# A change to a kernel

A Trainium2 kernel in Tile. Each change is traced through the code before it is run; then its result is given, and at the end why.

## The inputs

From the reference program:

~~~python
D_MODEL = 1024
BATCH = 1
SEQ = 256
DEPTH = 2
N_A_LAYERS = DEPTH // 2
N_B_LAYERS = DEPTH - N_A_LAYERS
D_FF = 2816
RMS_EPS = 1e-6
S5_GROUP = 16
S5_GROUPS = D_MODEL // S5_GROUP
S5_STATE = 64
S5_DT_MIN = 1e-3
S5_DT_MAX = 1e-1
N_HEADS = 8
HEAD_DIM = D_MODEL // N_HEADS
N_KV_HEADS = 2
KV_GROUP = N_HEADS // N_KV_HEADS
ROPE_DIM = HEAD_DIM // 4
ROPE_THETA = 500000.0
MOBA_BLOCK = 256
MOBA_TOPK = 3
Q_BLOCK = 64
NEG_INF = -1e30
kernel_name = "yoco_s5_moba_macaron"
_drawn_inputs = setup_inputs
def setup_inputs(seed: int = 0) -> dict:
    key = jax.random.key(seed)
    ks = jax.random.split(key, 24)
    f32 = jnp.float32
    def nrm(k, shape, scale):
        return jax.random.normal(k, shape, f32) * scale
    x = jax.random.normal(ks[0], (BATCH, SEQ, D_MODEL), f32)
    norm_g = 1.0 + nrm(ks[1], (DEPTH, 3, D_MODEL), 0.02)
    ffn_w_in = nrm(ks[2], (DEPTH, 2, D_MODEL, 2 * D_FF), D_MODEL ** -0.5)
    ffn_w_out = nrm(ks[3], (DEPTH, 2, D_FF, D_MODEL), D_FF ** -0.5)
    n_idx = jnp.arange(S5_STATE, dtype=f32)
    s5_a_re = -0.5 + nrm(ks[4], (N_A_LAYERS, S5_GROUPS, S5_STATE), 0.01)
    s5_a_im = jnp.pi * n_idx + nrm(ks[5], (N_A_LAYERS, S5_GROUPS, S5_STATE), 0.01)
    s5_log_step = jax.random.uniform(ks[6], (N_A_LAYERS, S5_GROUPS), f32,
                                     float(np.log(S5_DT_MIN)), float(np.log(S5_DT_MAX)))
    b_scale = (2.0 * S5_GROUP) ** -0.5
    s5_b_re = nrm(ks[7], (N_A_LAYERS, S5_GROUPS, S5_STATE, S5_GROUP), b_scale)
    s5_b_im = nrm(ks[8], (N_A_LAYERS, S5_GROUPS, S5_STATE, S5_GROUP), b_scale)
    c_scale = S5_STATE ** -0.5
    s5_c_re = nrm(ks[9], (N_A_LAYERS, S5_GROUPS, S5_GROUP, S5_STATE), c_scale)
    s5_c_im = nrm(ks[10], (N_A_LAYERS, S5_GROUPS, S5_GROUP, S5_STATE), c_scale)
    s5_d = nrm(ks[11], (N_A_LAYERS, D_MODEL), 1.0)
    s5_w_glu = nrm(ks[12], (N_A_LAYERS, D_MODEL, 2 * D_MODEL), D_MODEL ** -0.5)
    kv_norm_g = 1.0 + nrm(ks[13], (D_MODEL,), 0.02)
    w_k = nrm(ks[14], (D_MODEL, N_KV_HEADS * HEAD_DIM), D_MODEL ** -0.5)
    w_v = nrm(ks[15], (D_MODEL, N_KV_HEADS * HEAD_DIM), D_MODEL ** -0.5)
    w_q = nrm(ks[16], (N_B_LAYERS, D_MODEL, N_HEADS * HEAD_DIM), D_MODEL ** -0.5)
    w_o = nrm(ks[17], (N_B_LAYERS, N_HEADS * HEAD_DIM, D_MODEL), (N_HEADS * HEAD_DIM) ** -0.5)
    final_g = 1.0 + nrm(ks[18], (D_MODEL,), 0.02)
    return {"x": x, "norm_g": norm_g, "ffn_w_in": ffn_w_in, "ffn_w_out": ffn_w_out,
            "s5_a_re": s5_a_re, "s5_a_im": s5_a_im, "s5_log_step": s5_log_step,
            "s5_b_re": s5_b_re, "s5_b_im": s5_b_im, "s5_c_re": s5_c_re, "s5_c_im": s5_c_im,
            "s5_d": s5_d, "s5_w_glu": s5_w_glu, "kv_norm_g": kv_norm_g, "w_k": w_k, "w_v": w_v,
            "w_q": w_q, "w_o": w_o, "final_g": final_g}
def setup_inputs(seed=0):
    import zlib
    import numpy as np
    out = dict(_drawn_inputs(seed))
    spreads = {}
    factors = {'norm_g': 3.075,
     's5_a_re': 8.0,
     's5_b_re': 2.789,
     's5_b_im': 2.718,
     's5_c_re': 2.807,
     's5_c_im': 2.772,
     'kv_norm_g': 8.0,
     'final_g': 2.909}
    for name, (base, spread) in spreads.items():
        noise = np.random.default_rng([zlib.crc32(name.encode()), seed]).standard_normal(out[name].shape)
        drawn = base * np.exp(spread * noise) if base else spread * noise
        out[name] = __import__('jax').numpy.asarray(drawn.astype(out[name].dtype))
    for name, factor in factors.items():
        out[name] = (out[name] * factor).astype(out[name].dtype)
    return out
~~~

## The kernel

This version passes the check below. Parts that the changes do not touch are left out, as marked.

~~~python
import math
from contextlib import ExitStack
import numpy as np
import concourse.bass as bass
import concourse.tile as tile
from concourse import mybir
from concourse._compat import with_exitstack
F32 = mybir.dt.float32
F32R = mybir.dt.float32r
I32 = mybir.dt.int32
AF = mybir.ActivationFunctionType
ALU = mybir.AluOpType
AX = mybir.AxisListType
PE = mybir.EngineType.PE
SP = mybir.EngineType.SP
D = 1024
SEQ = 256
DFF = 2816
FC = 256
NCH = DFF // FC
DEFER = 3
EPS = 1e-6
G = 64
GC = 16
NST = 64
CL = 4
NJ = SEQ // CL
HEADS, HD, KVH, ROT = 8, 128, 2, 32
THETA = 500000.0
NEG = -1e30
GR = 1024
PARTS = (2, 2)
WARM = (20, 2, 2)
URGENT = 400
def ends(defer):
    return [(0, 0), (1, 0)] + [(n, q) for n in range(2) for q in range(1, defer)]
def granules(i):
    out = []
    def std(w, k0, cols):
        out.append(np.concatenate([w[(k0 + k) * 128:(k0 + k + 1) * 128, cols] for k in range(2)], axis=1))
    def wide(w, k, c):
        out.append(np.concatenate([w[k * 128:(k + 1) * 128, x] for x in c], axis=1))
    def ffn(w_in, w_out, defer=DEFER):
        def inp(c):
            g = np.concatenate([w_in[:, c * FC:(c + 1) * FC], w_in[:, DFF + c * FC:DFF + (c + 1) * FC]], axis=1)
            for k in range(4):
                std(g, 2 * k, slice(0, 512))
        inp(0)
        for c in range(NCH):
            if c + 1 < NCH:
                inp(c + 1)
            if c < NCH - defer:
                for k in range(2):
                    wide(w_out, 2 * c + k, [slice(0, 1024)])
        for n, q in ends(defer):
            std(w_out, 2 * (NCH - defer + q), slice(n * 512, n * 512 + 512))
    wi, wo = i["ffn_w_in"], i["ffn_w_out"]
    ffn(wi[0, 0], wo[0, 0], 2)
    glu = i["s5_w_glu"][0]
    for n in range(2):
        for k in range(8):
            wide(glu, k, [slice(n * 512, n * 512 + 512), slice(D + n * 512, D + n * 512 + 512)])
    ffn(wi[0, 1], wo[0, 1])
    kv = np.concatenate([i["w_k"], i["w_v"]], axis=1)
    for k in range(4):
        std(kv, 2 * k, slice(0, 512))
    ffn(wi[1, 0], wo[1, 0])
    for n in range(2):
        for k in range(4):
            std(i["w_q"][0], 2 * k, slice(n * 512, n * 512 + 512))
    for n, k in ((0, 0), (0, 1), (1, 0), (1, 1), (0, 2), (1, 2), (0, 3), (1, 3)):
        std(i["w_o"][0], 2 * k, slice(n * 512, n * 512 + 512))
    ffn(wi[1, 1], wo[1, 1], 2)
    return np.stack(out)
def layout(i):
    x = i["x"][0].reshape(NJ, CL, D).transpose(1, 0, 2).reshape(SEQ, D)
    a = {}
    a["w"] = granules(i)
    a["x"] = x.reshape(2, 128, D)
    a["xt"] = x.T.reshape(8, 128, SEQ).transpose(1, 0, 2)
    ng = i["norm_g"]
    gains = [ng[0, 0], ng[0, 2], ng[1, 0], ng[1, 1], ng[1, 2], i["kv_norm_g"]]
    a["ng"] = np.stack([g.reshape(8, 128).T for g in gains], axis=1)
    a["fg"] = i["final_g"]
    def per_row(v):
        v = v.reshape(32, 2, 1, GC)
        return np.broadcast_to(v, (32, 2, CL, GC)).reshape(32, 128).T
    a["sng"] = per_row(ng[0, 1])
    a["sd"] = per_row(i["s5_d"][0])
    def both(u, v):
        return np.concatenate([u, v], axis=0)
# ... lines 92 to 98 left out
    ident = np.eye(128, dtype=np.float32)
    sgn = np.where(np.arange(128) < 64, -1.0, 1.0).astype(np.float32)[:, None]
    row = np.arange(128)
    dmask = ((row % 64) // GC == CL - 1)[:, None] & ((row % GC)[:, None] == np.arange(GC)[None, :])
# ... lines 103 to 107 left out
    rope = rope.reshape(2, 128, 64).transpose(1, 0, 2).reshape(128, 128)
    a["cst"] = np.concatenate([ident, sgn, dmask.astype(np.float32), tri, rope], axis=1)
    return {k: np.ascontiguousarray(v, dtype=np.float32) for k, v in a.items()}
@with_exitstack
def yoco(ctx: ExitStack, tc: tile.TileContext, w, x, xt, ng, fg, sng, sd, sp, sb, sc, cst, out):
    nc = tc.nc
    PSUM = bass.MemoryType.PSUM
    const = ctx.enter_context(tc.tile_pool(name="const", bufs=1))
    small = ctx.enter_context(tc.tile_pool(name="small", bufs=2))
    ring = ctx.enter_context(tc.tile_pool(name="ring", bufs=4))
    xtp = ctx.enter_context(tc.tile_pool(name="xtp", bufs=1))
    psw = ctx.enter_context(tc.tile_pool(name="psw", bufs=4, space=PSUM))
    psa = ctx.enter_context(tc.tile_pool(name="psa", bufs=4, space=PSUM))
    dram = ctx.enter_context(tc.tile_pool(name="dram", bufs=1, space=bass.MemoryType.DRAM))
    def wbank(name):
        return psw.tile([128, 512], F32, tag="w", name=name)
    def abank(name):
        return psa.tile([128, 512], F32, tag="a", name=name)
    NG = w.shape[0]
    AHEAD = 3
    BG = 900
    got, state = {}, {"n": 0, "use": 0, "bg": None, "end": NG}
    def fetch():
        n = state["n"]
        if n >= NG:
            return
        state["n"] += 1
        raw = ring.tile([128, GR], F32, tag="raw", name="raw", bufs=3)
        hi = ring.tile([128, GR], F32R, tag="hi", name="hi")
        lo = ring.tile([128, GR], F32R, tag="lo", name="lo")
        step = 512 if n < 7 else GR
        for o in range(0, GR, step):
            s = slice(o, o + step)
            nc.sync.dma_start(raw[:, s], w[n][:, s])
            state["hi", n] = nc.scalar.activation(hi[:, s], raw[:, s], AF.Copy)
            state["lo", n] = nc.vector.tensor_tensor(lo[:, s], raw[:, s], hi[:, s].bitcast(F32), op=ALU.subtract)
        got[n] = (hi, lo)
    def take():
        n = state["use"]
        state["use"] += 1
        while state["n"] <= min(n + AHEAD, state["end"] - 1):
            fetch()
        if state["bg"] is not None:
            work = 0
            with tc.issue_after(state["lo", n + 1].ins), tc.issue_after(state["hi", n + 1].ins):
                while work < BG and (cost := next(state["bg"], None)) is not None:
                    work += cost
        return got.pop(n)
    spark = const.tile([128, 1], F32, name="spark")
    def table(func, after):
        nc.scalar.activation(spark[0:after.shape[0]], after, func, scale=0.0)
    def mm3(bank, lhs, rhs, first, last):
        lh, ll = lhs
        wh, wl = rhs
        nc.tensor.matmul(bank, lh, wh, start=first, stop=False)
        nc.tensor.matmul(bank, lh, wl, start=False, stop=False)
        nc.tensor.matmul(bank, ll, wh, start=False, stop=last)
    def std(lhs, banks, k0, first, last, mid=None):
        hi, lo = take()
        for t in range(2):
            for k in range(2):
                c = slice(k * 512, k * 512 + 512)
                mm3(banks[t], lhs(k0 + k, t), (hi[:, c], lo[:, c]), first and k == 0, last and k == 1)
            if t == 0 and mid is not None:
                mid()
    def wide(lhs, banks, k0, first, last, mid=None):
        hi, lo = take()
        for n in range(2):
            for t in range(2):
                c = slice(n * 512, n * 512 + 512)
                mm3(banks[n][t], lhs(k0, t), (hi[:, c], lo[:, c]), first, last)
            if n == 0 and mid is not None:
                mid()
    ctile = const.tile([128, 401], F32, name="ctile")
    nc.gpsimd.dma_start(ctile, cst)
    ident = ctile[:, 0:128]
    sgn = ctile[:, 128:129]
    sgn_n = const.tile([128, 1], F32, name="sgn_n")
    nc.gpsimd.tensor_scalar(sgn_n, sgn, -1.0, None, op0=ALU.mult)
    dmask = ctile[:, 129:145]
    tri = ctile[:, 145:273]
    rope = ctile[:, 273:401].rearrange("p (t f) -> p t f", t=2)
    ngt = const.tile([128, 6, 8], F32, name="ngt")
    xs = [[const.tile([128, 512], F32, name=f"x{t}{h}") for h in range(2)] for t in range(2)]
    xn = [[const.tile([128, 512], F32, name=f"y{t}{h}") for h in range(2)] for t in range(2)]
    def xt_tiles(h, v=None):
        p, v = (xtp, "") if v is None else (v, "k")
        return (p.tile([128, 4, SEQ], F32R, tag=f"xh{h}{v}", name=f"xh{h}{v}", bufs=1),
                p.tile([128, 4, SEQ], F32R, tag=f"xl{h}{v}", name=f"xl{h}{v}", bufs=1))
    def lhs_of(tiles):
        def lhs(k, t):
            a, b = tiles[k // 4]
            return a[:, k % 4, t * 128:t * 128 + 128], b[:, k % 4, t * 128:t * 128 + 128]
        return lhs
    def split_scaled(dst, blk, src, gain):
        h, l = dst
        nc.scalar.activation(h[:, blk, :], src, AF.Copy, scale=gain)
        nc.vector.scalar_tensor_tensor(l[:, blk, :], src, gain, h[:, blk, :].bitcast(F32),
                                       op0=ALU.mult, op1=ALU.subtract)
    def transposed(xx, h, versions, bank=wbank):
        dsts = [(xt_tiles(h, v), gi) for v, gi in versions]
        banks = []
        for bp in range(2):
            b = bank("xT")
            bv = b.rearrange("p (k t) -> p k t", k=2)
            for k in range(2):
                for t in range(2):
                    c = (2 * bp + k) * 128
                    nc.tensor.transpose(bv[:, k, t * 128:t * 128 + 128], xx[t][h][:, c:c + 128], ident)
            banks.append(bv)
        for dst, gi in dsts:
            for bp in range(2):
                for k in range(2):
                    blk = 2 * bp + k
                    with tc.high_priority(offset=URGENT if h else 0):
                        split_scaled(dst, blk, banks[bp][:, k, :], ngt[:, gi, 4 * h + blk:4 * h + blk + 1])
        return [d for d, _ in dsts]
    def sumsq_tile():
        return small.tile([128, 4], F32, tag="ss", name="ss")
    def sumsq(ss, xx, h, ts=(0, 1), urgent=False):
        with tc.high_priority(offset=URGENT if urgent else 0):
            for t in ts:
                junk = small.tile([128, 512], F32, tag="junk", name="junk", bufs=1)
                nc.scalar.activation(junk, xx[t][h], AF.Square, accum_out=ss[:, 2 * h + t:2 * h + t + 1])
    def rnorm_tile():
        return small.tile([128, 2], F32, tag="ry", name="ry")
    def rnorm(ss, urgent=False, out=None, ts=(0, 1)):
        y = rnorm_tile() if out is None else out
        w_ = small.tile([128, 2, 3], F32, tag="rw", name="rw")
# ... lines 237 to 252 left out
    def rnorm_root(m, out, urgent=False):
        w_ = small.tile([128, 2], F32, tag="rw2", name="rw2")
        with tc.high_priority(offset=URGENT if urgent else 0):
            nc.vector.reciprocal(w_[:, 0:1], m)
            nc.scalar.activation(w_[:, 1:2], w_[:, 0:1], AF.Sqrt, scale=-0.5)
            u = w_[:, 1:2]
            nc.vector.scalar_tensor_tensor(w_[:, 0:1], u, m, u, op0=ALU.mult, op1=ALU.mult)
            nc.vector.scalar_tensor_tensor(out, w_[:, 0:1], 1.5, u, op0=ALU.add, op1=ALU.mult)
    def ffn(pool, xx, lhs, r, head_mid, extra, tail_mid, tail, defer=DEFER, by_tile=False, late=False, then=None):
        acc = None
        gts = {}
        def chunk_in(c, mid_a=None, mid_b=None):
            banks = [wbank("pi") for _ in range(2)]
            for k in range(4):
                std(lhs, banks, 2 * k, k == 0, k == 3, mid=mid_a if k == 1 else None)
                if k == (2 if c == 1 and late else 1) and mid_b is not None:
                    mid_b()
            gs = []
            for t in range(2):
                sl = pool.tile([128, FC], F32, tag="sl", name="sl")
                g = pool.tile([128, FC], F32, tag=f"g{t}", name=f"g{t}")
# ... lines 274 to 282 left out
        def turn(c, gs):
            b = wbank("gT")
            bv = b.rearrange("p (k t) -> p k t", k=2)
            for k in range(2):
                for t in range(2):
                    nc.tensor.transpose(bv[:, k, t * 128:t * 128 + 128], gs[t][:, k * 128:k * 128 + 128], ident)
            gh = pool.tile([128, 2, SEQ], F32R, tag="gh", name="gh", bufs=(DEFER if by_tile else defer) + 2)
            gl = pool.tile([128, 2, SEQ], F32R, tag="gl", name="gl", bufs=(DEFER if by_tile else defer) + 2)
# ... lines 291 to 295 left out
        def glhs(k, t):
            gh, gl = gts[k // 2]
            return gh[:, k % 2, t * 128:t * 128 + 128], gl[:, k % 2, t * 128:t * 128 + 128]
        gs = chunk_in(0, mid_a=head_mid)
        for c in range(NCH):
# ... lines 301 to 307 left out
            if c < NCH - defer:
                if acc is None:
                    acc = [[abank("acc") for _ in range(2)] for _ in range(2)]
                for k in range(2):
                    wide(glhs, acc, 2 * c + k, c == 0 and k == 0, False)
            if nxt is not None:
                gs = nxt
        def add(t, n, bank=None, c=slice(0, 512)):
            with tc.high_priority(offset=URGENT):
                src = acc[n][t] if bank is None else bank
                state["add"] = nc.vector.scalar_tensor_tensor(xx[t][n][:, c], src[:, c], 0.5, xx[t][n][:, c],
                                                              op0=ALU.mult, op1=ALU.add)
        if by_tile:
            order = ends(defer)
            held = {}
            for t in range(2):
                for n, q in order:
                    if t == 0:
                        held[n, q] = take()
                    hi, lo = held[n, q]
                    final = (t, n, q) == (1, 1, defer - 1)
                    cols = 256 if final else 512
                    for o in range(0, 512, cols):
                        bank = wbank("end") if o else acc[n][t]
                        for k in range(2):
                            c = slice(k * 512 + o, k * 512 + o + cols)
                            mm3(bank[:, o:o + cols], glhs(2 * (NCH - defer + q) + k, t), (hi[:, c], lo[:, c]),
                                o > 0 and k == 0, q == defer - 1 and k == 1)
                        if q == defer - 1:
                            if o:
                                add(t, n, bank, slice(o, o + cols))
                            else:
                                add(t, n)
                            tail(t, n, slice(o, o + cols))
                    if t == 0 and (n, q) == order[0]:
                        turn(NCH - 1, last_gs)
                order = sorted(order)
            return
        for n, q in ends(defer):
            std(glhs, acc[n], 2 * (NCH - defer + q), False, q == defer - 1)
            if (n, q) == (0, 0):
                turn(NCH - 1, last_gs)
            if (n, q) == (1, defer - 2):
                tail_mid()
            if q == defer - 1:
                for t in range(2):
                    add(t, n)
                tail(n)
    with tc.manual_schedule(engines={PE, SP}):
        nc.vector.memset(spark, 0.0)
        table(AF.Silu, spark)
        nc.sync.dma_start(ngt, ng)
        xT = [xt_tiles(h) for h in range(2)]
        for i_ in range(4):
            raw = xn[i_ // 2][i_ % 2].rearrange("p (k t) -> p k t", k=2)
            nc.sync.dma_start(raw, xt[:, 2 * i_:2 * i_ + 2, :])
            for k in range(2):
                blk = 2 * i_ + k
                split_scaled(xT[blk // 4], blk % 4, raw[:, k, :], ngt[:, 0, blk:blk + 1])
            if i_ < 3:
                fetch()
        fetch()
        r = rnorm_tile()
        def first_norm():
            for h in range(2):
                for t in range(2):
                    nc.sync.dma_start(xs[t][h], x[t][:, 512 * h:512 * h + 512])
            ss = sumsq_tile()
            for h in range(2):
                sumsq(ss, xs, h)
            rnorm(ss, out=r)
        s5 = ExitStack()
        smat = s5.enter_context(tc.tile_pool(name="smat", bufs=1))
        Sm = smat.tile([128, 32, 128], F32, name="Sm")
        Tm = smat.tile([128, CL, 32 * GC], F32, name="Tm")
        Om = smat.tile([128, G, CL, GC], F32, name="Om")
        Ct = smat.tile([128, G, NJ], F32, name="Ct")
        St = smat.tile([128, G, NJ], F32, name="St")
        m4 = smat.tile([128, G], F32, name="m4")
        KN = xn[1][0].rearrange("p (g n) -> p g n", g=32)
        DD = xn[0][0].rearrange("p (g n) -> p g n", g=32)
        fp = ExitStack()
        fpool = fp.enter_context(tc.tile_pool(name="ffnA", bufs=2))
        bp_ = ExitStack()
        bpool = bp_.enter_context(tc.tile_pool(name="bld", bufs=1))
        KD = dram.tile([2, 7, GC, 512], F32, name="KD")
        V, Q = nc.vector, nc.gpsimd
        H = [slice(0, 64), slice(64, 128)]
        def s5_build():
            P = bpool.tile([128, 3, G], F32, name="P")
            Q.dma_start(P, sp)
            NGr = bpool.tile([128, 32], F32, name="NGr")
            Q.dma_start(NGr, sng)
            Dd = bpool.tile([128, 32], F32, name="Dd")
            Q.dma_start(Dd, sd)
            def load(tag, src, q):
                if q > 3:
                    return None
                t_ = bpool.tile([128, 2, 16, GC], F32, tag=tag, name=tag)
                Q.dma_start(t_, src[:, :, 16 * q:16 * q + 16, :])
                return t_
            inp = [load("B", sb, 0), load("C", sc, 0)]
            lr, li, ls = P[:, 0, :], P[:, 1, :], P[:, 2, :]
            free = [v[:, G * k:G * k + G] for v in (xn[0][1], xn[1][1]) for k in range(8)]
            n_ = [0]
            def new(dt=F32, keep=None):
                n_[0] += 1
                if isinstance(keep, str):
                    return free.pop() if free else bpool.tile([128, G], F32, name=f"k{n_[0]}")
                if keep is not None:
                    return keep
                return bpool.tile([128, G], dt, tag="pt", name=f"pt{n_[0]}", bufs=7)
            def tt(a, b, op, keep=None):
                o = new(keep=keep)
                (V if op == ALU.max else Q).tensor_tensor(o, a, b, op=op)
                return o
            def ts(a, s1, op0, s2=None, op1=None, keep=None):
                o = new(keep=keep)
                if s2 is None:
                    Q.tensor_scalar(o, a, s1, None, op0=op0)
                else:
                    Q.tensor_scalar(o, a, s1, s2, op0=op0, op1=op1)
                return o
            def stt(a, s, b, op0, op1, keep=None):
                return tt(ts(a, s, op0), b, op1, keep=keep)
            MAG = 12582912.0
# ... lines 434 to 466 left out
            PI = 3.1415925
# ... lines 468 to 477 left out
            PW = bpool.tile([128, 5, 4, G], F32, name="PW")
            PR, PI_, PIS, PRS, PIN = range(5)
            def pw(e):
                return PW[:, PR, 4 - e, :], PW[:, PI_, 4 - e, :]
            def cmul(u, v, out=None):
                out = out or (new(keep="r"), new(keep="i"))
                a1 = tt(u[0], v[0], ALU.mult)
                a2 = tt(u[1], v[1], ALU.mult)
                tt(a1, a2, ALU.subtract, keep=out[0])
                a1 = tt(u[0], v[1], ALU.mult)
                a2 = tt(u[1], v[0], ALU.mult)
                tt(a1, a2, ALU.add, keep=out[1])
                return out
# ... lines 491 to 507 left out
            t1 = tt(t1, rd, ALU.mult)
            cis = ts(t1, sgn, ALU.mult, keep="cis")
            yield BG
            cmul(pw(1), pw(1), pw(2))
            cmul(pw(2), pw(1), pw(3))
            yield BG
            cmul(pw(2), pw(2), pw(4))
            Q.tensor_scalar(PW[:, PIS], PW[:, PI_], sgn, None, op0=ALU.mult)
            Q.tensor_scalar(PW[:, PRS], PW[:, PR], sgn, -1.0, op0=ALU.mult, op1=ALU.mult)
            Q.tensor_scalar(PW[:, PIN], PW[:, PI_], -1.0, None, op0=ALU.mult)
            m2 = tt(mag, mag, ALU.mult)
# ... lines 519 to 521 left out
            tmp = [bpool.tile([128, 32], F32, name=f"wt{z_}") for z_ in "abc"]
            def square(src, name):
                dst = [bpool.tile([128, 32], F32, name=name + z_) for z_ in "ri"]
                for h, ur, ui in src:
                    for o, x_, y_ in ((tmp[0], ur, ur), (tmp[1], ui, ui), (tmp[2], ur, ui)):
                        Q.tensor_tensor(o[h], x_, y_, op=ALU.mult)
                Q.tensor_tensor(dst[0], tmp[0], tmp[1], op=ALU.subtract)
                Q.tensor_tensor(dst[1], tmp[2], tmp[2], op=ALU.add)
                return dst
# ... lines 531 to 537 left out
            def big(tag, name, bufs):
                return bpool.tile([128, 1024], F32, tag=tag, name=name, bufs=bufs)
            for z_ in range(2):
                TC = big("E", "TC", 2).rearrange("p (g n) -> p g n", g=16)
                TS = big("E", "TS", 2).rearrange("p (g n) -> p g n", g=16)
# ... lines 543 to 557 left out
                SN = big("tmp", "SN", 1).rearrange("p (g n) -> p g n", g=16)
# ... lines 559 to 565 left out
            def bc(v, q):
                return v[:, 16 * q:16 * q + 16].unsqueeze(2).to_broadcast([128, 16, GC])
            def pwb(z_, e0, q):
                return PW[:, z_, e0:4, 16 * q:16 * q + 16].unsqueeze(3).to_broadcast([128, 4 - e0, 16, GC])
            def over(v, n):
                return v.unsqueeze(1).to_broadcast([128, n, 16, GC])
            def turned(q, E, CC):
                kb = wbank("kern")
                kv_ = kb[:, 0:256].rearrange("p (q c) -> p q c", q=8)
                for pr in range(8):
                    nc.tensor.matmul(kv_[:, pr, :], E[:, 2 * pr:2 * pr + 2].rearrange("p a s c -> p (a s c)"),
                                     CC[:, 2 * pr:2 * pr + 2].rearrange("p a c -> p (a c)"), start=True, stop=True)
                for g2 in range(2):
                    V.tensor_tensor(KN[H[g2], 8 * q:8 * q + 8, :], kv_[H[g2], :, 16 * g2:16 * g2 + 16],
                                    DD[H[g2], 8 * q:8 * q + 8, :], op=ALU.add)
                yield
                for half in range(2):
                    b = wbank("Strn")
                    bv = b.rearrange("p (q c) -> p q c", q=4)
                    for k in range(4):
                        pr = 4 * half + k
                        nc.tensor.transpose(bv[:, k, :], E[:, 2 * pr:2 * pr + 2].rearrange("p a s c -> p (a s c)"),
                                            ident)
                    for k in range(4):
# ... lines 590 to 593 left out
            for q in range(4):
                gs = slice(16 * q, 16 * q + 16)
                B_, C_ = inp
                E = big("E", "E", 2).rearrange("p (g s c) -> p g s c", g=16, s=CL)
                cB = E[:, :, CL - 1, :]
                cB2 = bpool.tile([128, 16, GC], F32, tag="cB2", name="cB2")
                CC = bpool.tile([128, 16, GC], F32, tag="CC", name="CC")
# ... lines 601 to 615 left out
                next(turn_, None)
                nc.scalar.activation(CC, C_[:, 0], AF.Copy, scale=sgn_n)
                V.tensor_tensor(t3, over(cB2, 3), pwb(PIS, 1, q), op=ALU.mult)
                yield 870
# ... lines 620 to 642 left out
            for g2 in range(2):
                k0 = KD[g2, 0, 0]
                src = bass.AP(tensor=k0.tensor, offset=k0.offset, ap=[[512, 64], [GC * 512, CL], [1, 512]])
                Q.dma_start(Tm[H[g2]], src)
            bp_.close()
# ... lines 648 to 650 left out
        def tail_a0(n):
            sumsq(hold["ss"], xs, n, urgent=True)
        state["bg"] = s5_build()
        state["end"] = 68
        ffn(fpool, xs, lhs_of(xT), r, first_norm, None, lambda: None, tail_a0, defer=2, late=True, then=AF.Gelu_apprx_tanh)
        for _ in state["bg"]:
            pass
        state["bg"] = None
        fp.close()
        r = rnorm(hold["ss"], urgent=True)
        xd = dram.tile([CL, NJ, D], F32, name="xd")
        def away():
            for h in range(2):
                for t in range(2):
                    nc.sync.dma_start(xd[2 * t:2 * t + 2, :, 512 * h:512 * h + 512].rearrange("s j f -> (s j) f"),
                                      xs[t][h])
        def back():
            for h in range(2):
                for t in range(2):
                    nc.sync.dma_start(xn[t][h], xd[:, 32 * t:32 * t + 32, 512 * h:512 * h + 512].rearrange("s j f -> j s f"))
        sw = s5.enter_context(tc.tile_pool(name="sw", bufs=2))
        Gz = []
        for b in range(2):
            g1 = sw.tile([128, 8, NJ], F32, name=f"G1{b}", bufs=1)
            g2 = sw.tile([128, 8, NJ], F32, name=f"G2{b}", bufs=1)
            mt = sw.tile([128, 8, NJ], F32, name=f"Mt{b}", bufs=1)
            for t_ in (g1, g2, mt):
                nc.gpsimd.memset(t_[:, :, 0:1], 0.0)
            Gz.append((g1, g2, mt))
        Uz = []
        for b in range(3):
            u = sw.tile([128, 4, 2, NJ], F32, name=f"U{b}", bufs=1)
            nc.gpsimd.memset(u, 0.0)
            Uz.append(u)
        yT = [xt_tiles(h, sw) for h in range(2)]
        st = {}
        def s5_u(b):
            Hc = sw.tile([64, 8, CL, GC], F32, tag="Hc", name="Hc")
            hc = [None, None]
            for s_ in range(CL):
                t, sl = s_ // 2, s_ % 2
                src = xs[t][b // 4][64 * sl:64 * sl + 64, 128 * (b % 4):128 * (b % 4) + 128]
                rs = r[64 * sl:64 * sl + 64, t:t + 1]
                if b == 0 and s_ % 2:
                    hc[1] = V.tensor_scalar(Hc[:, :, s_, :], src.rearrange("p (g c) -> p g c", c=GC), rs, None, op0=ALU.mult)
                else:
                    with ExitStack() as order:
                        if b > 0:
                            order.enter_context(tc.issue_after(st[b - 1]["ins"]))
                        hc[0] = nc.scalar.activation(Hc[:, :, s_, :], src.rearrange("p (g c) -> p g c", c=GC), AF.Copy,
                                                     scale=rs)
            if b == 0:
                with tc.issue_after(hc[0].ins), tc.issue_after(hc[1].ins):
                    fetch()
            ub = wbank("u")
            uv = ub[:, 0:256].rearrange("p (q j) -> p q j", q=4)
            for q in range(4):
                nc.tensor.transpose(uv[:, q, :], Hc[:, 2 * q:2 * q + 2].rearrange("p g s c -> p (g s c)"),
                                    ident[0:64, 0:64])
            U = Uz[b % 3]
            for g2 in range(2):
                ps = slice(64 * g2, 64 * g2 + 64)
                done = nc.scalar.activation(U[ps, :, g2, :], uv[ps], AF.Copy)
            O2 = sw.tile([128, 8, CL, GC], F32, tag="O2", name="O2")
            for hh in range(2):
                nc.gpsimd.dma_start(O2[64 * hh:64 * hh + 64], Om[64 - 64 * hh:128 - 64 * hh, 8 * b:8 * b + 8])
            st[b] = {"U": U, "O2": O2, "ins": done.ins}
        def s5_x(b, parts=1):
            U = st[b]["U"]
            xb = wbank("xst")
            g1, g2_, mt = Gz[b % 2]
            M1 = sw.tile([128, 8, NJ], F32, tag="M1", name="M1", bufs=1)
            M2 = sw.tile([128, 8, NJ], F32, tag="M2", name="M2", bufs=1)
            Z = sw.tile([128, 8, NJ], F32, tag="Z", name="Z", bufs=1)
            for q in range(4):
                nc.tensor.matmul(xb[:, 128 * q:128 * q + 128], Sm[:, 4 * b + q, :],
                                 U[:, q].rearrange("p g j -> p (g j)"), start=True, stop=True)
            n = 8 // parts
            for o in range(0, 8, n):
                v, gs = slice(o, o + n), slice(8 * b + o, 8 * b + o + n)
                X = xb.rearrange("p (g j) -> p g j", g=8)[:, v]
                C, S, m1, m2, z, m = Ct[:, gs, :], St[:, gs, :], M1[:, v], M2[:, v], Z[:, v], mt[:, v]
                with ExitStack() as order:
                    if b > 0:
                        order.enter_context(tc.issue_after(st[b - 1]["done"]))
                    nc.vector.tensor_tensor(m1, X, C, op=ALU.mult)
                nc.vector.scalar_tensor_tensor(m2[0:64], X[64:128], -1.0, S[64:128], op0=ALU.mult, op1=ALU.mult)
                nc.vector.scalar_tensor_tensor(m2[64:128], X[0:64], -1.0, S[0:64], op0=ALU.mult, op1=ALU.mult)
                nc.vector.tensor_tensor(m1, m1, m2, op=ALU.add)
                with tc.issue_after(st[b]["ins"]):
                    nc.scalar.activation(m[:, :, 1:NJ], m4[:, gs].unsqueeze(2).to_broadcast([128, n, NJ - 1]), AF.Copy)
                nc.vector.tensor_tensor_scan(z.rearrange("p g j -> p (g j)"), m.rearrange("p g j -> p (g j)"),
                                             m1.rearrange("p g j -> p (g j)"), 0.0, op0=ALU.mult, op1=ALU.add)
                e = slice(0, NJ - 1)
                nc.vector.tensor_tensor(g1[:, v, 1:NJ], z[:, :, e], C[:, :, e], op=ALU.mult)
                last = nc.vector.tensor_tensor(g2_[:, v, 1:NJ], z[:, :, e], S[:, :, e], op=ALU.mult)
            st[b]["done"] = last.ins
        def s5_yu(b):
            U = st[b]["U"]
            yb = wbank("y")
            st[b]["Y"] = Y = yb[0:64].rearrange("p (g f) -> p g f", g=8)
            for g in range(8):
                pr = 4 * b + g // 2
                nc.tensor.matmul(Y[:, g, :], U[:, g // 2, g % 2, :], Tm[:, :, GC * pr:GC * pr + GC],
                                 start=g == 0, stop=False)
        def s5_y(b, groups=range(8)):
            if "Y" not in st[b]:
                s5_yu(b)
            Y, O2 = st[b]["Y"], st[b]["O2"]
            g1, g2_, _ = Gz[b % 2]
            for g in groups:
                nc.tensor.matmul(Y[:, g, :], g1[:, g, :], Om[:, 8 * b + g].rearrange("p t c -> p (t c)"),
                                 start=False, stop=False)
                nc.tensor.matmul(Y[:, g, :], g2_[:, g, :], O2[:, g].rearrange("p t c -> p (t c)"),
                                 start=False, stop=g == 7)
            if groups[-1] < 7:
                return
            Yg = sw.tile([64, CL, 8, GC], F32, tag="Yg", name="Yg")
            nc.scalar.activation(Yg.rearrange("p t g c -> p g t c"), Y.rearrange("p g (t c) -> p g t c", c=GC),
                                 AF.Gelu_apprx_tanh)
            st[b]["Yg"] = Yg
            if b == 7:
                table(AF.Sigmoid, Yg[:, CL - 1, 7, GC - 1:GC])
        def s5_t(b):
            Yg = st[b]["Yg"]
            tb = wbank("yT")
            tv = tb[:, 0:256].rearrange("p (t j) -> p t j", t=CL)
            for t_ in range(CL):
                nc.tensor.transpose(tv[:, CL - 1 - t_, :], Yg[:, t_].rearrange("p g c -> p (g c)"), ident[0:64, 0:64])
            h, l = yT[b // 4]
            hv = h[:, b % 4].rearrange("p (j t) -> p t j", t=CL)
            lv = l[:, b % 4].rearrange("p (j t) -> p t j", t=CL)
            nc.scalar.activation(hv, tv, AF.Copy)
            with ExitStack() as order:
                if b < 7:
                    order.enter_context(tc.issue_after(st[b + 1]["done"]))
                nc.vector.tensor_tensor(lv, tv, hv.bitcast(F32), op=ALU.subtract)
            del st[b]
        glu = [[abank("glu") for _ in range(2)] for _ in range(2)]
        ylhs = lhs_of(yT)
        idle = xT[0][0]
        def last_t():
            with tc.high_priority(offset=URGENT):
                s5_t(7)
        def warm(n):
            for _ in range(n):
                nc.tensor.matmul(glu[1][1], idle[:, 0, 0:128], idle[:, 0:2, :], start=True, stop=True)
        with tc.high_priority(offset=URGENT):
            warm(WARM[0])
            s5_u(0)
            warm(WARM[1])
            s5_x(0, PARTS[0])
            away()
            s5_yu(0)
            s5_u(1)
            warm(WARM[2])
            s5_x(1, PARTS[1])
            s5_y(0)
            s5_yu(1)
            s5_u(2)
        state["end"] = NG
        for i_ in range(2, 8 + 2):
            with tc.high_priority(offset=URGENT if i_ == 2 else 0):
                if i_ < 9:
                    s5_t(i_ - 2)
                if i_ < 8:
                    s5_x(i_)
                if i_ < 9:
                    s5_y(i_ - 1)
                if i_ + 1 < 8:
                    s5_u(i_ + 1)
            with ExitStack() as order:
                if i_ < 8:
                    order.enter_context(tc.issue_after(st[i_]["ins"]))
                    order.enter_context(tc.issue_after(st[i_ - 1]["done"]))
                wide(ylhs, glu, i_ - 2, i_ == 2, i_ == 9, mid=last_t if i_ == 8 else None)
            if i_ == 5:
                back()
        xs = xn
        def glu_out(banks, n):
            for t in range(2):
                sg = sw.tile([128, 512], F32, tag="M1" if t == 0 else "M2", name="sg", bufs=1)
                nc.scalar.activation(sg, banks[1][t], AF.Sigmoid)
                nc.vector.tensor_tensor(sg, banks[0][t], sg, op=ALU.mult)
                nc.vector.tensor_tensor(xs[t][n], xs[t][n], sg, op=ALU.add)
        ss = sumsq_tile()
        glu_out(glu, 0)
        sumsq(ss, xs, 0)
        glu = [[abank("glu") for _ in range(2)] for _ in range(2)]
        xT = []
        for k in range(8):
            wide(ylhs, glu, k, k == 0, k == 7)
            if k == 5:
                xT.append(transposed(xs, 0, [(None, 1)])[0])
        glu_out(glu, 1)
        sumsq(ss, xs, 1)
        s5.close()
        r = rnorm(ss)
        fb = ExitStack()
        fpool = fb.enter_context(tc.tile_pool(name="ffnB", bufs=2))
        bx = fb.enter_context(tc.tile_pool(name="bx", bufs=1))
        def head(gains, xT_, then=None):
            def mid():
                xT_.append(transposed(xs, 1, gains, abank)[0])
                if then is not None:
                    table(then, xT_[1][0][:, 3, 0:1].bitcast(F32))
            return mid
        def lazy(lst):
            def lhs(k, t):
                return lhs_of(lst)(k, t)
            return lhs
        box = {}
        def tails(gains):
            box["ss"] = sumsq_tile()
            box["xT"] = []
            def tail_mid():
                box["xT"].append(transposed(xs, 0, gains))
            def tail(n):
                sumsq(box["ss"], xs, n)
            return tail_mid, tail
        tm, tl = tails([(bx, 5), (None, 2)])
        ffn(fpool, xs, lazy(xT), r, head([(None, 1)], xT, AF.Silu), None, tm, tl)
        r = rnorm(box["ss"])
        first = box["xT"]
        xK, xT = [first[0][0]], [first[0][1]]
        kv = [wbank("kv") for _ in range(2)]
        def kv_mid():
            d = transposed(xs, 1, [(bx, 5), (None, 2)], abank)
            xK.append(d[0])
            xT.append(d[1])
        for k in range(4):
            std(lazy(xK), kv, 2 * k, k == 0, k == 3, mid=kv_mid if k == 1 else None)
        kT = bx.tile([128, KVH, SEQ], F32, name="kT")
        Vt = bx.tile([128, 2, KVH, HD], F32, name="Vt")
        ksb = bx.tile([128, 2, KVH, HD], F32, name="ksb")
        def rotary(v, t, heads):
            cs = rope[:, t, 0:32].unsqueeze(1).to_broadcast([128, heads, 32])
            a = bx.tile([128, heads, 32], F32, tag="ra", name="ra", bufs=2)
            b = bx.tile([128, heads, 32], F32, tag="rb", name="rb", bufs=2)
            nc.vector.tensor_tensor(a, v[:, :, 0:32], cs, op=ALU.mult)
            nc.vector.tensor_tensor(b[:, :, 0:16], v[:, :, 16:32],
                                    rope[:, t, 32:48].unsqueeze(1).to_broadcast([128, heads, 16]), op=ALU.mult)
            nc.vector.tensor_tensor(b[:, :, 16:32], v[:, :, 0:16],
                                    rope[:, t, 48:64].unsqueeze(1).to_broadcast([128, heads, 16]), op=ALU.mult)
            nc.vector.tensor_tensor(v[:, :, 0:32], a, b, op=ALU.add)
# ... lines 896 to 901 left out
        def k_turn():
            b = wbank("kT")
            bv = b.rearrange("p (h t) -> p h t", h=KVH)
            for h in range(KVH):
                for t in range(2):
                    nc.tensor.transpose(bv[:, h, t * 128:t * 128 + 128], ksb[:, t, h, :], ident)
            nc.scalar.activation(kT, bv, AF.Copy)
        tm, tl = tails([(None, 3)])
        ffn(fpool, xs, lazy(xT), r, None, lambda c: k_turn() if c == 0 else None, tm, tl, then=AF.Exp)
        r = rnorm(box["ss"])
        rq = small.tile([128, 2], F32, tag="rq2", name="rq2")
        nc.vector.tensor_scalar(rq, r, HD ** -0.5, None, op0=ALU.mult)
        xT = [box["xT"][0][0]]
        at = ExitStack()
        ap_ = at.enter_context(tc.tile_pool(name="attn", bufs=2))
        qs, qT, P_, pts, oT = {}, {}, {}, {}, {}
        def q_proj(n, mid=None, after={}):
            banks = [wbank("q") for _ in range(2)]
            for k in range(4):
                std(lazy(xT), banks, 2 * k, k == 0, k == 3, mid=mid if k == 1 else None)
                if k in after:
                    after[k]()
            qs[n] = []
            for t in range(2):
                q = ap_.tile([128, 4, HD], F32, tag=f"q{t}", name=f"q{t}")
# ... lines 927 to 930 left out
        def q_turn(n):
            qT[n] = ap_.tile([128, 4, SEQ], F32, tag="qT", name="qT")
            for hp in range(2):
                b = wbank("qTp")
                bv = b.rearrange("p (h t) -> p h t", h=2)
                for h in range(2):
                    for t in range(2):
                        nc.tensor.transpose(bv[:, h, t * 128:t * 128 + 128], qs[n][t][:, 2 * hp + h, :], ident)
                with tc.high_priority(offset=URGENT):
                    nc.scalar.activation(qT[n][:, 2 * hp:2 * hp + 2, :], bv, AF.Copy)
        def scores(n, bank):
            P_[n] = {}
            for t in range(2):
                kw = 128 * (t + 1)
                per = 512 // kw
                for h0 in range(0, 4, per):
                    b = bank("sc")
                    bv = b.rearrange("p (h k) -> p h k", h=per)
                    for h in range(per):
                        nc.tensor.matmul(bv[:, h, :], qT[n][:, h0 + h, t * 128:t * 128 + 128], kT[:, n, 0:kw],
                                         start=True, stop=True)
                    with tc.high_priority(offset=URGENT):
                        dg = bv[:, :, kw - 128:kw]
                        nc.vector.tensor_tensor(dg, dg, tri.unsqueeze(1).to_broadcast([128, per, 128]), op=ALU.add)
                        mx = ap_.tile([128, 4], F32, tag="mx", name="mx", bufs=4)
                        nc.vector.tensor_reduce(out=mx[:, 0:per], in_=bv, op=ALU.max, axis=AX.X)
                        nc.vector.tensor_scalar(mx[:, 0:per], mx[:, 0:per], NEG, -1.0, op0=ALU.max, op1=ALU.mult)
                        p = ap_.tile([128, per, kw], F32, tag="p", name="p", bufs=6)
                        sm = ap_.tile([128, 4], F32, tag="sm", name="sm", bufs=4)
# ... lines 960 to 968 left out
        def pv_turn(n, h):
            b = wbank("pT")
            nc.tensor.transpose(b[:, 0:128], P_[n][0, h], ident)
            nc.tensor.transpose(b[:, 128:256], P_[n][1, h][:, 0:128], ident)
            nc.tensor.transpose(b[:, 256:384], P_[n][1, h][:, 128:256], ident)
            pt = ap_.tile([128, 384], F32, tag="pt", name="pt", bufs=4)
            with tc.high_priority(offset=URGENT):
                if h % 2 == 0:
                    nc.scalar.activation(pt, b[:, 0:384], AF.Copy)
                else:
                    nc.vector.tensor_copy(pt, b[:, 0:384])
            pts[n, h] = pt
        def pv_mul(n, hp):
            ob = wbank("ov")
            ov = ob.rearrange("p (h t) -> p h t", h=2)
            for h in range(2):
                pt = pts[n, 2 * hp + h]
                nc.tensor.matmul(ov[:, h, 0:128], Vt[:, 0, n, :], pt[:, 0:128], start=True, stop=True)
                nc.tensor.matmul(ov[:, h, 128:256], Vt[:, 0, n, :], pt[:, 128:256], start=True, stop=False)
                nc.tensor.matmul(ov[:, h, 128:256], Vt[:, 1, n, :], pt[:, 256:384], start=False, stop=True)
            if hp == 0:
                oT[n] = (ap_.tile([128, 4, SEQ], F32R, tag="oh", name="oh"),
                         ap_.tile([128, 4, SEQ], F32R, tag="ol", name="ol"))
            oh, ol = (z[:, 2 * hp:2 * hp + 2, :] for z in oT[n])
            with tc.high_priority(offset=URGENT):
                nc.scalar.activation(oh, ov, AF.Copy)
                nc.vector.tensor_tensor(ol, ov, oh.bitcast(F32), op=ALU.subtract)
        q_proj(0, mid=head([(None, 3)], xT))
        q_proj(1, after={0: lambda: q_turn(0), 1: lambda: scores(0, abank)})
        for h in range(3):
            pv_turn(0, h)
# ... lines 1000 to 1003 left out
        scores(1, wbank)
        acc = [[abank("oacc") for _ in range(2)] for _ in range(2)]
        olhs = lambda k, t: tuple(z[:, k % 4, t * 128:t * 128 + 128] for z in oT[k // 4])
        for n, k in ((0, 0), (0, 1), (1, 0)):
# ... lines 1008 to 1016 left out
        ss = sumsq_tile()
        xT = []
        def add_o(n):
            for t in range(2):
                with tc.high_priority(offset=URGENT):
                    nc.vector.tensor_tensor(xs[t][n], xs[t][n], acc[n][t], op=ALU.add)
            sumsq(ss, xs, n)
        std(olhs, acc[0], 6, False, True)
        add_o(0)
        std(olhs, acc[1], 6, False, True, mid=lambda: xT.append(transposed(xs, 0, [(None, 4)])[0]))
        add_o(1)
        r = rnorm(ss)
        at.close()
        fgb = bx.tile([128, D], F32, name="fgb")
        nc.gpsimd.dma_start(fgb, bass.AP(tensor=fg.tensor, offset=fg.offset, ap=[[0, 128], [1, D]]))
        xg = [fpool.tile([128, D], F32, name=f"xg{t}", bufs=1) for t in range(2)]
        rl = [rnorm_tile() for _ in range(2)]
        part, late = {}, []
        def finish(t, n, c):
            o = slice(512 * n + c.start, 512 * n + c.stop)
            s_ = small.tile([128, 2], F32, tag="sf", name="sf", bufs=3)
            junk = small.tile([128, 512], F32, tag="junk", name="junk", bufs=1)
            with tc.high_priority(offset=URGENT):
                nc.scalar.activation(junk[:, c], xs[t][n][:, c], AF.Square, accum_out=s_[:, 0:1])
            def sums():
                if t in part:
                    nc.vector.scalar_tensor_tensor(s_[:, 1:2], s_[:, 0:1], -0.5 / D, part[t], op0=ALU.mult, op1=ALU.add)
                else:
                    nc.vector.tensor_scalar(s_[:, 1:2], s_[:, 0:1], -0.5 / D, -0.5 * EPS, op0=ALU.mult, op1=ALU.add)
                part[t] = s_[:, 1:2]
                nc.gpsimd.tensor_tensor(xg[t][:, o], xs[t][n][:, c], fgb[:, o], op=ALU.mult)
            if o.stop == D or n == 1:
                with tc.high_priority(offset=URGENT), tc.issue_after(state["add"].ins):
# ... lines 1050 to 1056 left out
            g = rl[t][:, 0:1]
            rnorm_root(part[t], g, urgent=True)
            cut = 416
            with tc.high_priority(offset=URGENT):
                nc.scalar.activation(xg[t][:, 0:cut], xg[t][:, 0:cut], AF.Copy, scale=g)
                nc.vector.tensor_scalar(xg[t][:, cut:D], xg[t][:, cut:D], g, None, op0=ALU.mult)
            for o, q in ((slice(cut, D), nc.sync), (slice(0, cut), nc.scalar)):
                q.dma_start(out[0, 128 * t:128 * t + 128, o], xg[t][:, o])
        ffn(fpool, xs, lazy(xT), r, head([(None, 4)], xT), None, None, finish, defer=2, by_tile=True,
            then=AF.Sqrt)
        fb.close()
_ORDER = ["w", "x", "xt", "ng", "fg", "sng", "sd", "sp", "sb", "sc", "cst"]
def kernel(**inputs):
    import concourse.bacc as _bacc
    import concourse.tile as _tile
    from concourse.bass_utils import run_bass_kernel_spmd as _run
    arrays = layout({k: np.asarray(v) for k, v in inputs.items()})
    nc = _bacc.Bacc("TRN2", target_bir_lowering=False, num_devices=1)
    args = [nc.dram_tensor(f"in_{n}", arrays[n].shape, F32, kind="ExternalInput").ap() for n in _ORDER]
    args.append(nc.dram_tensor("out_0", (1, SEQ, D), F32, kind="ExternalOutput").ap())
    with _tile.TileContext(nc) as tc:
        yoco(tc, *args)
    r = _run(nc, [{f"in_{n}": arrays[n] for n in _ORDER}], core_ids=[0])
    return r.results[0]["out_0"]
~~~

## The check

Each version is built for the chip and then run in the instruction-level simulator with its race detector on. The run must end, and the outputs must be finite and agree with the reference within bounds. A version can fail by a data race, a semaphore race, a deadlock, NaN or inf, wrong values, a read of memory that it has not written, or a refusal by the build. The simulator fills memory that was never written with NaN and refuses most reads of bytes that still belong to an earlier tile. Tile gives a tile its slot at its first write; tiles of one tag take their slots in the order in which the code first writes them, while other ready work may be reordered; a deadlock over slots is found when the kernel is built.

## Change 1, to the kernel above

~~~diff
--- before.py
+++ after.py
@@ -30,7 +30,8 @@
 NEG = -1e30
 GR = 1024
 PARTS = (2, 2)
-WARM = (20, 2, 2)
+CPOS = 1
+WARM = (20, 2, 2, 12)
 URGENT = 400
 def ends(defer):
     return [(0, 0), (1, 0)] + [(n, q) for n in range(2) for q in range(1, defer)]
@@ -178,12 +179,13 @@
                 mm3(banks[n][t], lhs(k0, t), (hi[:, c], lo[:, c]), first, last)
             if n == 0 and mid is not None:
                 mid()
+    def warm(n, bank, lhs, rhs):
+        for _ in range(n):
+            nc.tensor.matmul(bank, lhs, rhs, start=True, stop=True)
     ctile = const.tile([128, 401], F32, name="ctile")
-    nc.gpsimd.dma_start(ctile, cst)
     ident = ctile[:, 0:128]
     sgn = ctile[:, 128:129]
     sgn_n = const.tile([128, 1], F32, name="sgn_n")
-    nc.gpsimd.tensor_scalar(sgn_n, sgn, -1.0, None, op0=ALU.mult)
     dmask = ctile[:, 129:145]
     tri = ctile[:, 145:273]
     rope = ctile[:, 273:401].rearrange("p (t f) -> p t f", t=2)
@@ -356,16 +358,22 @@
     with tc.manual_schedule(engines={PE, SP}):
         nc.vector.memset(spark, 0.0)
         table(AF.Silu, spark)
-        nc.sync.dma_start(ngt, ng)
         xT = [xt_tiles(h) for h in range(2)]
         for i_ in range(4):
             raw = xn[i_ // 2][i_ % 2].rearrange("p (k t) -> p k t", k=2)
             nc.sync.dma_start(raw, xt[:, 2 * i_:2 * i_ + 2, :])
+            if i_ == 0:
+                nc.sync.dma_start(ngt, ng)
+                nc.vector.memset(xT[1][0][:, 0:2, :].bitcast(F32), 0.0)
+                warm(WARM[3], abank("warm"), xT[1][0][:, 0, 0:128], xT[1][0][:, 0:2, :])
             for k in range(2):
                 blk = 2 * i_ + k
                 split_scaled(xT[blk // 4], blk % 4, raw[:, k, :], ngt[:, 0, blk:blk + 1])
             if i_ < 3:
                 fetch()
+            if i_ == CPOS:
+                nc.sync.dma_start(ctile, cst)
+                nc.gpsimd.tensor_scalar(sgn_n, sgn, -1.0, None, op0=ALU.mult)
         fetch()
         r = rnorm_tile()
         def first_norm():
@@ -788,22 +796,19 @@
             del st[b]
         glu = [[abank("glu") for _ in range(2)] for _ in range(2)]
         ylhs = lhs_of(yT)
-        idle = xT[0][0]
+        idle = glu[1][1], xT[0][0][:, 0, 0:128], xT[0][0][:, 0:2, :]
         def last_t():
             with tc.high_priority(offset=URGENT):
                 s5_t(7)
-        def warm(n):
-            for _ in range(n):
-                nc.tensor.matmul(glu[1][1], idle[:, 0, 0:128], idle[:, 0:2, :], start=True, stop=True)
         with tc.high_priority(offset=URGENT):
-            warm(WARM[0])
+            warm(WARM[0], *idle)
             s5_u(0)
-            warm(WARM[1])
+            warm(WARM[1], *idle)
             s5_x(0, PARTS[0])
             away()
             s5_yu(0)
             s5_u(1)
-            warm(WARM[2])
+            warm(WARM[2], *idle)
             s5_x(1, PARTS[1])
             s5_y(0)
             s5_yu(1)
~~~

### Trace

1. The diff, hunk by hunk.
 - Constants: adds `CPOS = 1` and makes `WARM` a four-tuple, `(20, 2, 2, 12)`.
 - `warm` becomes an outer helper with `n, bank, lhs, rhs`. The `ctile` load and the `sgn_n` computation leave the top of the kernel.
 - Prologue loop: the `ngt` load moves behind the first `raw` load. A VectorE memset of `xT[1][0][:, 0:2, :]` appears, then 12 matmuls into a new `abank("warm")` (pool `psa`, tag `"a"`, 4 slots). At `i_ == 1` the `ctile` load goes to the SP queue, with `sgn_n` behind it on GpSimd.
 - s5 part: `idle` becomes a tuple of bank, lhs and rhs. The inner `warm` is removed and its three calls pass `*idle`.

2. Names and indices. `WARM[3]` exists and is 12; `WARM[0]`, `[1]`, `[2]` keep 20, 2, 2. The printed code defines no other `warm`, and the outer one stands in `yoco` before its first call. `idle` now captures `glu[1][1]` when the tuple is built. Could that be another bank than the one the old closure found? `glu` is rebound only after `glu_out(glu, 0)`, well past `warm(WARM[2], *idle)`, so the bank is the same. `xT` at that point is still the list of two pairs from the prologue, so `xT[0][0]` is `xh0`, as before.

3. Does anything read `ctile` before its new write? `ident`, `sgn`, `dmask`, `tri` and `rope` are views, taken without any access. In order, the code now does: `memset(spark)`, `table`, trip 0 (raw load, ngt load, memset, warm, two splits, fetch), trip 1 (raw load, two splits, fetch), then `nc.sync.dma_start(ctile, cst)`. The warm matmuls take operands from `xh1`, not `ident`. `split_scaled` reads `raw` and `ngt`, and `fetch` reads `raw` of the ring. The first printed `ident` use is in `turn`, reached from `ffn` after the loop. `sgn` is first read by the moved `tensor_scalar`, one line after the load. `sgn_n` is first read in `s5_build`, a generator advanced only from `take`. Every read is traced after the write, so Tile puts a wait on each.

4. `ngt`. Its readers are the splits, which follow `nc.sync.dma_start(ngt, ng)` in trip 0; no split stands before the `if i_ == 0` block. `ngt[:, 0, 0:1]` for `blk` 0 is covered. The load is the whole `[128, 6, 8]` tile, so all gains are present later.

5. The memset. `xT[1][0]` is `[128, 4, 256]` in F32R. The slice `0:2` covers 512 elements per partition, 2 KiB. Lhs `[:, 0, 0:128]` and rhs `[:, 0:2, :]` (128 x 512) both lie inside the zeroed range, so no NaN fill is read. The memset has 4-byte elements on VectorE in SBUF, a legal place. The view is `.bitcast(F32)`, a size-preserving reinterpretation that the code elsewhere applies to reads.

6. Is an F32R matmul operand acceptable when its bytes come through an F32 view? The previous `idle` was written by an activation with F32R output, so this is a new kind of producer. Zero is representable in either format, so the value is unaffected. Whether a build check demands an F32R-typed producer is something the Trainium skill does not say. No printed line shows a refusal; a small residual risk remains.

7. Who overwrites `xh1`? Trip 0 splits go to `xT[0]` blocks 0, 1 and trip 1 splits to `xT[0]` blocks 2, 3. Trip 2 has `blk` 4 and 5, so `xT[1]`, blocks 0 and 1: exactly the zeroed bytes. ScalarE writes `h[:, 0, :]` over data the warm matmuls read, and over the memset. Both earlier accesses are traced first, so write-after-read on TensorE and write-after-write on VectorE are recorded and waited on. Trip 3 fills blocks 2 and 3, untouched by the memset. By the first `std` with `k0 = 4`, real data stands in every block.

8. Slots of the `xh1` tag. The tile has `bufs=1`, and its first write is now the memset rather than a split. Does the tag order alter? `xh0`, `xl0`, `xh1`, `xl1` are separate tags, and later tiles of `xh1` come from `transposed`, much later. The order within each tag stays.

9. The PSUM bank. `[128, 512]` F32 is 2 KiB, one bank. `psw` with 4 and `psa` with 4 fill 8 banks, and the warm tile uses an existing slot, so no bank is added. The matmul output has 512 fp32 columns, within one bank. The operand shapes are those `idle` had.

10. Can it deadlock with `acc`? The first `ffn` asks for four `abank("acc")`. The warm tile holds one slot until its last accessor, matmul 12 of the warm group. TensorE is manually scheduled, with the warm group first on its queue, waiting only on the VectorE memset. That memset waits on nothing from TensorE. So the slot is released before `wide(glhs, acc, ...)` comes up. The fourth `acc` bank reuses it by a write from the same engine, and the PSUM page of the Trainium skill says matmuls complete in program order.

11. Accumulation state. Each warm matmul has `start=True`, so it clears the bank's bits and overwrites. `acc` begins with `first` true at `c == 0 and k == 0`, which also clears the bank. Leftover bits from the warm group therefore do not reach a sum. Nobody reads the warm bank, so no other engine can collide with it during the 12 matmuls.

12. The SP queue, also in manual order: raw0, ngt, granule 0, raw1, granule 1, ctile, raw2, granule 2, raw3, granule 3. Ring `raw` has 3 slots, so granule 3 waits for granule 0's hi and lo. Those need ScalarE and VectorE, which may also hold splits waiting on raw0 and ngt, all issued earlier on SP. The trip 2 splits wait on the warm matmuls, which need no DMA. `ctile` waits for no earlier reader. No cycle forms.

13. The GpSimd queue. The `sgn_n` instruction used to follow a DMA on its own queue; it now waits on an SP DMA's completion. `P`, `NGr` and the rest come later in `s5_build`, and nothing SP issues before `ctile` needs them. The HWDGE load is plain F32 to F32 with no cast, which that path allows. Its 128 partitions of 401 contiguous elements are far below 65,535 descriptors per engine.

14. Neighbours on VectorE. The new memset sits between the `spark` memset and the trip 0 lo split; their bytes differ. It has no tensor input, so the two-input quadrant hazard does not arise. ScalarE's `table(AF.Silu, spark)` is unchanged.

15. Omitted parts of `turn`, `chunk_in` and `s5_build` may read `ctile` or `sgn`, but all run after the loop.

16. Weighing. No ordering, slot, bank or value fault was found. The riskiest new access is the overwrite of `xh1` blocks 0 and 1 at trip 2 while warm matmuls read them. It is closed by the traced tile dependency from `warm(WARM[3], ...)` to the `split_scaled` call. The F32 view of the memset feeding an F32R matmul is the remaining doubt. The version is expected to pass.

Verdict before the run: it passes the check (chance of passing: 85 in 100).

### Result

The version passed the check.

## Why change 1 passed

A near version read memory that it had not written, or went out of bounds:

~~~text
RuntimeError: Attempt to read data for sbuf tensor ctile_76 (id: 7) accessed memory that's uninitialized
~~~

From that version to this one:

~~~diff
--- before.py
+++ after.py
@@ -187,5 +187,4 @@
     sgn = ctile[:, 128:129]
     sgn_n = const.tile([128, 1], F32, name="sgn_n")
-    nc.gpsimd.tensor_scalar(sgn_n, sgn, -1.0, None, op0=ALU.mult)
     dmask = ctile[:, 129:145]
     tri = ctile[:, 145:273]
@@ -375,4 +374,5 @@
             if i_ == CPOS:
                 nc.sync.dma_start(ctile, cst)
+                nc.gpsimd.tensor_scalar(sgn_n, sgn, -1.0, None, op0=ALU.mult)
         fetch()
         r = rnorm_tile()
~~~

The easiest place to break was the constant tile. `ident`, `sgn`, `dmask`, `tri` and `rope` are only views of `ctile`, so moving the load is safe as long as no instruction that reads a view is traced before `nc.sync.dma_start(ctile, cst)`. One reader stood at the top of the kernel, the `sgn_n` computation. The change moves it to the line directly after the load, inside `if i_ == CPOS:`. Tile then sees write before read and orders the GpSimd read behind the SP DMA.

The near version differs only in where that line stands. It kept `nc.gpsimd.tensor_scalar(sgn_n, sgn, -1.0, ...)` beside the `sgn_n` allocation while the load already sat in the loop. The message names `ctile_76` as uninitialized. The reader is this instruction: its place is the only difference between the two versions, and with the line moved behind the load the run passes. The deciding rule follows from the code and the message: a read of an SBUF tile is ordered behind a write only if that write is already traced, and most reads of bytes that nothing has written yet, this one included, are refused by the simulator.

The other new risk is the zeroed `xT[1][0]` range. Its memset precedes `warm(WARM[3], ...)`, and the splits of trip 2, which overwrite those bytes, are traced after the matmuls. The warm bank is never read, and `acc` starts with `first` true, so no sum inherits its contents.

The trace in hindsight. Step 3 decided it: it placed the moved `tensor_scalar` one line after the load and found no earlier reader, which is exactly the place where the near version failed. Steps 7, 10 and 11 close the overwrite of blocks 0 and 1, the fourth `acc` slot and the bank's bits. One clause of step 3 is false: `s5_build` is not advanced only from `take`, since `for _ in state["bg"]: pass` after the first `ffn` drains what is left of it. Both places come after the prologue loop, so the step's conclusion stands. The pass settles step 6's doubt for the builder and simulator: a memset through `.bitcast(F32)` is accepted as producer of an F32R matmul operand. It does not settle the chip, which was not run. Step 15 rested on left-out lines, as did step 3's ordering of readers after the loop; the pass supports both.

To carry over. When a load of a shared constant tile is moved later in a Tile kernel, follow every view of that tile to its first instruction and check that each is traced after the new load, including small derived constants computed beside the old one.
